# A change to a kernel

A Trainium2 kernel in Tile. Each change is traced through the code before it is run; then its result is given, and at the end why.

## The inputs

From the reference program:

~~~python
D_MODEL = 2048
BATCH = 1
SEQ = 256
DEPTH = 1
HYENA_WIDTH = 1024
CONV_WIDTH = 3
FILTER_EMB_DIM = 33
FILTER_HIDDEN = 64
DECAY_TARGET = 1e-2
FAST_DECAY_PCT = 0.3
SLOW_DECAY_PCT = 1.5
DECAY_SHIFT = 0.05
N_HEADS = 8
QK_NOPE_DIM = 128
QK_ROPE_DIM = 64
V_HEAD_DIM = 128
Q_LORA_RANK = 512
KV_LORA_RANK = 256
ROPE_THETA = 10000.0
Q_BLOCK = 128
ATTN_WIDTH = N_HEADS * V_HEAD_DIM
MIX_WIDTH = HYENA_WIDTH + ATTN_WIDTH
IN_PROJ_WIDTH = 3 * HYENA_WIDTH + Q_LORA_RANK + KV_LORA_RANK + QK_ROPE_DIM
D_FF = 5632
NORM_EPS = 1e-6
kernel_name = "hybrid_hyena_mla_convffn_sandwich"
_drawn_inputs = setup_inputs
def setup_inputs(seed: int = 0) -> dict:
    key = jax.random.key(seed)
    ks = jax.random.split(key, 32)
    f32 = jnp.float32
    def nrm(k, shape, scale):
        return jax.random.normal(k, shape, f32) * scale
    def gain(k, n):
        return 1.0 + 0.05 * jax.random.normal(k, (DEPTH, n), f32)
    return {
        "x": nrm(ks[0], (BATCH, SEQ, D_MODEL), 1.0),
        "pre_mix_gain": gain(ks[1], D_MODEL),
        "w_in": nrm(ks[2], (DEPTH, D_MODEL, IN_PROJ_WIDTH), D_MODEL ** -0.5),
        "hyena_conv_w": nrm(ks[3], (DEPTH, CONV_WIDTH, 3 * HYENA_WIDTH), CONV_WIDTH ** -0.5),
        "hyena_conv_b": nrm(ks[4], (DEPTH, 3 * HYENA_WIDTH), 0.02),
        "filt_w1": nrm(ks[5], (DEPTH, FILTER_EMB_DIM, FILTER_HIDDEN), FILTER_EMB_DIM ** -0.5),
        "filt_b1": nrm(ks[6], (DEPTH, FILTER_HIDDEN), 0.02),
        "filt_freq1": 1.0 + 0.1 * jax.random.normal(ks[7], (DEPTH, FILTER_HIDDEN), f32),
        "filt_w2": nrm(ks[8], (DEPTH, FILTER_HIDDEN, FILTER_HIDDEN), FILTER_HIDDEN ** -0.5),
        "filt_b2": nrm(ks[9], (DEPTH, FILTER_HIDDEN), 0.02),
        "filt_freq2": 1.0 + 0.1 * jax.random.normal(ks[10], (DEPTH, FILTER_HIDDEN), f32),
        "filt_w3": nrm(ks[11], (DEPTH, FILTER_HIDDEN, 2 * HYENA_WIDTH), FILTER_HIDDEN ** -0.5),
        "hyena_bias": nrm(ks[12], (DEPTH, HYENA_WIDTH), 0.5),
        "q_norm_gain": gain(ks[13], Q_LORA_RANK),
        "w_uq": nrm(ks[14], (DEPTH, Q_LORA_RANK, N_HEADS * (QK_NOPE_DIM + QK_ROPE_DIM)), Q_LORA_RANK ** -0.5),
        "kv_norm_gain": gain(ks[15], KV_LORA_RANK),
        "w_ukv": nrm(ks[16], (DEPTH, KV_LORA_RANK, N_HEADS * (QK_NOPE_DIM + V_HEAD_DIM)), KV_LORA_RANK ** -0.5),
        "hyena_out_gain": gain(ks[17], HYENA_WIDTH),
        "attn_out_gain": gain(ks[18], ATTN_WIDTH),
        "w_out": nrm(ks[19], (DEPTH, MIX_WIDTH, D_MODEL), MIX_WIDTH ** -0.5),
        "post_mix_gain": gain(ks[20], D_MODEL),
        "pre_ffn_gain": gain(ks[21], D_MODEL),
        "w_up": nrm(ks[22], (DEPTH, D_MODEL, 2 * D_FF), D_MODEL ** -0.5),
        "ffn_conv_w": nrm(ks[23], (DEPTH, CONV_WIDTH, D_FF), CONV_WIDTH ** -0.5),
        "ffn_conv_b": nrm(ks[24], (DEPTH, D_FF), 0.02),
        "w_down": nrm(ks[25], (DEPTH, D_FF, D_MODEL), D_FF ** -0.5),
        "post_ffn_gain": gain(ks[26], D_MODEL),
    }
def setup_inputs(seed=0):
    import zlib
    import numpy as np
    out = dict(_drawn_inputs(seed))
    spreads = {}
    factors = {'hyena_conv_b': 2.808, 'filt_b1': 3.223, 'ffn_conv_b': 5.011}
    for name, (base, spread) in spreads.items():
        noise = np.random.default_rng([zlib.crc32(name.encode()), seed]).standard_normal(out[name].shape)
        drawn = base * np.exp(spread * noise) if base else spread * noise
        out[name] = __import__('jax').numpy.asarray(drawn.astype(out[name].dtype))
    for name, factor in factors.items():
        out[name] = (out[name] * factor).astype(out[name].dtype)
    return out
~~~

## The kernel

This version passes the check below. Parts that the changes do not touch are left out, as marked.

~~~python
import math
from contextlib import ExitStack
import numpy as np
import concourse.bacc as bacc
import concourse.bass as bass
import concourse.tile as tile
from concourse import mybir
from concourse.bass_utils import run_bass_kernel_spmd
from concourse.masks import make_identity
F32 = mybir.dt.float32
F32R = mybir.dt.float32r
AF = mybir.ActivationFunctionType
ALU = mybir.AluOpType
AX = mybir.AxisListType
P = 128
D = 2048
S = 256
KD = D // P
HW = 1024
NH = 8
RQ = 512
RKV = 256
ROPE = 64
DFF = 5632
NF = DFF // P
EPS = 1e-6
EMB = 33
FH = 64
SCALE = (128 + ROPE) ** -0.5
MAGIC = 12582912.0
C1 = 6.28125
# ... lines 32 to 39 stand in the diff
V_HCB = 104
V_HBIAS = 128
V_QG = 136
V_KVG = 140
V_HG = 142
V_AG = 150
# ... lines 46 to 48 left out
def _body(ctx, tc, a):
# ... lines 50 to 52 left out
    const = ctx.enter_context(tc.tile_pool(name="const", bufs=1))
    wp = ctx.enter_context(tc.tile_pool(name="wp", bufs=4))
    psA = ctx.enter_context(tc.tile_pool(name="psA", bufs=4, space=bass.MemoryType.PSUM))
    psB = ctx.enter_context(tc.tile_pool(name="psB", bufs=4, space=bass.MemoryType.PSUM))
    def acc(name):
        return psA.tile([P, 512], F32, tag="acc", name=name)
    def mi(name):
        return psB.tile([P, 512], F32, tag="mi", name=name)
    vec = const.tile([P, V_ALL], F32, name="vec")
    ident = const.tile([P, P], F32, name="ident")
    ones = const.tile([P, P], F32, name="ones")
    neghalf = const.tile([P, 1], F32, name="neghalf")
    def vc(i):
        return vec[:, i : i + 1]
    def split(dst, src):
        nc.scalar.copy(dst[0], src)
        nc.vector.tensor_sub(dst[1], src, dst[0].bitcast(F32))
    def split_scaled(hi, lo, src, g):
        nc.scalar.activation(hi, src, AF.Copy, scale=g)
        nc.vector.scalar_tensor_tensor(lo, src, g, hi.bitcast(F32), op0=ALU.mult, op1=ALU.subtract)
    def mm3(ps, lh, ll, rh, rl, first, last):
        nc.tensor.matmul(ps, lhsT=lh, rhs=rh, start=first, stop=False)
        nc.tensor.matmul(ps, lhsT=lh, rhs=rl, start=False, stop=False)
        nc.tensor.matmul(ps, lhsT=ll, rhs=rh, start=False, stop=last)
    def wmm(ps, wh, wl, xt, first, last):
        nc.tensor.matmul(ps, lhsT=wh, rhs=xt, start=first, stop=False)
        nc.tensor.matmul(ps[:, :, 0, :], lhsT=wl, rhs=xt[:, :, 0, :], start=False, stop=last)
    def as4(ps):
        return ps.rearrange("p (b j t) -> p b j t", b=2, j=2)
# ... lines 82 to 85 left out
    def stage(src, n, name, pool=None):
        raw = wp.tile([P, 1024], F32, tag="raw", name=name)
        nc.sync.dma_start(raw[:, :n], src)
        pool = pool or wp
        h = pool.tile([P, 1024], F32R, tag="wh", name=name + "h")
        l = pool.tile([P, 1024], F32R, tag="wl", name=name + "l")
        split((h[:, :n], l[:, :n]), raw[:, :n])
        return h, l
    def rms_scale(ss, n, name, pool, bufs=4):
        v = pool.tile([P, 1], F32, tag="rv", name=name + "v", bufs=bufs)
        nc.vector.tensor_scalar(v, ss, 1.0 / n, EPS, op0=ALU.mult, op1=ALU.add)
        r = pool.tile([P, 1], F32, tag="rr", name=name + "r", bufs=bufs)
        nc.gpsimd.tensor_tensor(r, v, neghalf, op=ALU.pow)
        return r
    def bcast_rows(ps, r, b, pool, nm):
# ... lines 101 to 106 stand in the diff
    xTp = l_stack.enter_context(tc.tile_pool(name="xTp", bufs=1, side="left"))
    xT = [xTp.tile([P, 2, 2, P], F32R, name=f"xT{k}") for k in range(KD)]
    ya = [yp.tile([P, S], F32, name=f"ya{i}") for i in range(8)]
    yh = [yp.tile([P, S], F32, name=f"yh{i}") for i in range(8)]
    sqa = yp.tile([P, S], F32, name="sqa")
    sqh = yp.tile([P, S], F32, name="sqh")
    rbx = yp.tile([P, S], F32, name="rbx")
    rope = yp.tile([P, 2, 2, ROPE], F32, name="rope")
    tabk = [spec.tile([P, 2, 2, P], F32R, name=f"tabk{i}") for i in range(2)]
    tabf = [spec.tile([P, 2, 2, P], F32R, name=f"tabf{i}") for i in range(2)]
    tabi = [spec.tile([P, 2, 2, S], F32R, name=f"tabi{i}") for i in range(2)]
    h2 = spec.tile([FH, S], F32, name="h2")
    pre_stack = es()
    pre = pre_stack.enter_context(tc.tile_pool(name="pre", bufs=1, side="right"))
    x = a["x"]
    zT = pre.tile([EMB, S], F32, name="zT")
    fv = pre.tile([FH, 4], F32, name="fv")
# ... lines 124 to 166 stand in the diff
                                op0=ALU.add, op1=ALU.mult)
        kk = pre.tile([FH, S], F32, tag="skk", name=name + "k")
        nc.vector.tensor_scalar(kk, arg, 1.0 / (2 * math.pi), MAGIC, op0=ALU.mult, op1=ALU.add)
        nc.vector.tensor_scalar(kk, kk, -MAGIC, None, op0=ALU.add)
        for c in (C1, C2, C3):
# ... lines 172 to 196 stand in the diff
        sin2 = rope[:, b, 1, 32:64].unsqueeze(1).to_broadcast((P, n, 32))
        t = pool.tile([P, n, ROPE], F32, tag="rot", name="rot", bufs=2)
        nc.vector.tensor_tensor(dst, src, cosv, op=ALU.mult)
        nc.vector.tensor_tensor(t[:, :, 0:32], src[:, :, 32:64], sin1, op=ALU.mult)
# ... lines 201 to 240 stand in the diff
        pqs = [mi(f"q{g}{b}") for b in range(2)]
        for k in range(4):
            wh, wl = wq[k // 2]
            c = (k % 2) * 384
# ... lines 245 to 264 stand in the diff
        for h in range(2):
            for k in range(2):
                o = k * 512 + h * P
                mm3(kps[:, h * S : (h + 1) * S], wkv[0][:, o : o + P], wkv[1][:, o : o + P],
                    cT[4 + k][:, :, 0, :], cT[4 + k][:, :, 1, :], k == 0, k == 1)
        split(kT, kps)
        vps = mi(f"v{g}")
        for b in range(2):
            for k in range(2):
                o = k * 512 + 256
# ... lines 275 to 284 stand in the diff
                o = sc[:, b * S : (b + 1) * S]
                c = h * S + b * P
                mm3(o, qT[0][:, c : c + P], qT[1][:, c : c + P],
                    kT[0][:, h * S : (h + 1) * S], kT[1][:, h * S : (h + 1) * S], True, False)
                mm3(o, qr[0][:, b * P : (b + 1) * P], qr[1][:, b * P : (b + 1) * P],
                    kpr[h][0], kpr[h][1], False, True)
            mx = at.tile([P, 2], F32, tag="mx", name=f"mx{g}{h}", bufs=2)
            nc.vector.reduce_max(mx, sc.rearrange("p (b k) -> p b k", b=2), axis=AX.X)
            nc.vector.tensor_scalar(mx, mx, -SCALE, None, op0=ALU.mult)
            p = at.tile([P, 2, S], F32, tag="p", name=f"p{g}{h}", bufs=2)
            sm = at.tile([P, 2], F32, tag="sm", name=f"sm{g}{h}", bufs=2)
            for b in range(2):
                nc.scalar.activation(p[:, b, :], sc[:, b * S : (b + 1) * S], AF.Exp,
                                     bias=mx[:, b : b + 1], scale=SCALE, accum_out=sm[:, b : b + 1])
# ... lines 299 to 316 stand in the diff
                mm3(yps[:, 0:S], v[0][:, o : o + P], v[1][:, o : o + P],
                    ph[0][:, kb * S : (kb + 1) * S], ph[1][:, kb * S : (kb + 1) * S], kb == 0, kb == 1)
            i = 2 * g + h
            nc.scalar.copy(ya[i], yps[:, 0:S])
            square_sum(sqa, ya[i], i, "a")
    def square_sum(dst, y, i, nm):
        if i == 0:
            nc.gpsimd.tensor_tensor(dst, y, y, op=ALU.mult)
        else:
            t = yp.tile([P, S], F32, tag="sqt", name=f"sq{nm}{i}")
            nc.gpsimd.tensor_tensor(t, y, y, op=ALU.mult)
            nc.gpsimd.tensor_tensor(dst, dst, t, op=ALU.add)
    def conv3(dst, src, wv, bv):
        nc.scalar.activation(dst, src, AF.Identity, bias=vc(bv), scale=vc(wv + 1))
        nc.vector.scalar_tensor_tensor(dst[:, 1:], src[:, : S - 1], vc(wv), dst[:, 1:],
# ... lines 332 to 344 stand in the diff
            hw = hy.tile([P, 2, S], F32, tag=f"p{1 + par}", name=f"hw{i}{par}")
            nc.vector.tensor_mul(hw.rearrange("p d c -> p (d c)"), ph, win)
# ... lines 347 to 354 stand in the diff
                    hl[0][:, cs, :], hl[1][:, cs, :], True, True)
            eo.append(ps)
        o = hy.tile([P, 512], F32, tag="p1", name=f"Ko{i}")
        nc.scalar.mul(o, eo[1], 1.0 / S)
        K = [hy.tile([P, 2, S], F32, tag=f"K{ft}", name=f"K{i}{ft}") for ft in range(2)]
# ... lines 360 to 375 stand in the diff
            join(z, pss[c], hy, "jl", f"jl{i}{gi}{c}")
            nc.gpsimd.tensor_tensor(z, z, rbx, op=ALU.mult)
# ... lines 378 to 395 stand in the diff
            for cs in range(2):
                mm3(ps[:, cs * S : (cs + 1) * S], tabf[0][:, par, cs, :], tabf[1][:, par, cs, :],
                    uT[0][:, par, :], uT[1][:, par, :], True, True)
# ... lines 399 to 404 stand in the diff
        Y = []
        for ft in range(2):
            p1 = hy.tile([P, 2, S], F32, tag="p1", name=f"p1{i}{ft}")
            p2 = hy.tile([P, 2, S], F32, tag="p2", name=f"p2{i}{ft}")
            nc.vector.tensor_tensor(p1, PM[ft], K[ft][:, 0:1, :].to_broadcast((P, 2, S)), op=ALU.mult)
            nc.vector.tensor_tensor(p2, PM[ft], K[ft][:, 1:2, :].to_broadcast((P, 2, S)), op=ALU.mult)
            yv = PM[ft]
            if ft == 0:
                nc.gpsimd.tensor_tensor(yv[:, 0, :], p1[:, 0, :], p2[:, 1, :], op=ALU.subtract)
                nc.vector.tensor_tensor(yv[:, 1, :], p1[:, 1, :], p2[:, 0, :], op=ALU.add)
            else:
                nc.gpsimd.tensor_tensor(yv[:, 0, :], p1[:, 1, :], p2[:, 0, :], op=ALU.add)
                nc.vector.tensor_tensor(yv[:, 1, :], p1[:, 0, :], p2[:, 1, :], op=ALU.subtract)
# ... lines 418 to 423 stand in the diff
                for cs in range(2):
# ... lines 425 to 468 stand in the diff
    rb2 = hp.tile([P, S], F32, name="rb2")
    hn_stack = es()
    hnp = hn_stack.enter_context(tc.tile_pool(name="hnp", bufs=1, side="left"))
# ... lines 472 to 530 stand in the diff
            o = slice(c * 512, (c + 1) * 512)
            nc.vector.scalar_tensor_tensor(h[b][:, o], tmp[b][:, o], r1, h[b][:, o],
                                           op0=ALU.mult, op1=ALU.add)
            pt = acc(f"hT{b}{c}")
            for i in range(4):
                nc.tensor.transpose(pt[:, i * P : (i + 1) * P],
# ... lines 537 to 549 stand in the diff
    fpa = fpa_stack.enter_context(tc.tile_pool(name="fpa", bufs=1, side="right"))
    NFA = 12
    fT = [fpa.tile([P, 2, S], F32R, name=f"fT{k}") for k in range(NFA)]
    def up_tail(n, pg, pu):
        g = fq.tile([P, S], F32, tag="g", name=f"g{n}")
        u = fq.tile([P, S], F32, tag="u", name=f"u{n}")
        join(g, pg, fq, "jl", f"jg{n}")
        nc.gpsimd.tensor_tensor(g, g, rb2, op=ALU.mult)
        join(u, pu, fq, "jl", f"ju{n}")
        nc.gpsimd.tensor_tensor(u, u, rb2, op=ALU.mult)
        t = fq.tile([P, S], F32, tag="t", name=f"t{n}")
        conv3(t, g, V_FCW + 3 * n, V_FCB + n)
# ... lines 562 to 582 stand in the diff
            fT += [fpb.tile([P, 2, S], F32R, name=f"fT{k}") for k in range(NFA, NF)]
        pg, pu = as4(acc(f"pg{n}")), as4(mi(f"pu{n}"))
        chs = [stage(a["w_up"][n, kq], 1024, f"wup{n}{kq}") for kq in range(4)]
        for which, ps in ((0, pg), (1, pu)):
            for k in range(KD):
                wh, wl = chs[k // 4]
# ... lines 589 to 591 left out
    hn_stack.close()
    fin = ctx.enter_context(tc.tile_pool(name="fin", bufs=1, side="left"))
    gbf = fin.tile([P, D], F32, name="gbf")
    nc.gpsimd.dma_start(gbf, a["post_ffn_gain"].partition_broadcast(P))
    tmpf = [fin.tile([P, D], F32, name=f"tmpf{b}") for b in range(2)]
# ... lines 597 to 608 stand in the diff
    L = S
    t = np.linspace(0.0, 1.0, L, dtype=f32)[:, None]
    bands = (EMB - 1) // 2
    w = (f32(2.0 * math.pi) * np.arange(L, dtype=f32) / f32(L)).astype(f32)
# ... lines 613 to 618 left out
    win = (np.exp(-t * deltas[None, :]) + f32(0.05)).astype(f32)
    winb = win.copy()
    winb[0] = 0.0
    eo = np.concatenate([np.arange(0, L, 2), np.arange(1, L, 2)])
# ... lines 623 to 628 left out
    rope = np.stack([np.cos(ra), rs], 1).reshape(2, P, 2, ROPE).transpose(1, 0, 2, 3)
    i = np.arange(S, dtype=np.float64)
    half = math.pi * np.outer(2 * i + 1, 2 * i + 1) / 1024.0
# ... lines 632 to 648 left out
    wh = w_in[:, : 3 * HW].reshape(4, 4, P, 3, 4, 256)[:, :, :, [1, 2, 0]]
# ... lines 650 to 691 left out
~~~

## The check

Each version is built for the chip and then run in the instruction-level simulator with its race detector on. The run must end, and the outputs must be finite and agree with the reference within bounds. A version can fail by a data race, a semaphore race, a deadlock, NaN or inf, wrong values, a read of memory that it has not written, or a refusal by the build. The simulator fills memory that was never written with NaN and refuses most reads of bytes that still belong to an earlier tile. Tile gives a tile its slot at its first write; tiles of one tag take their slots in the order in which the code first writes them, while other ready work may be reordered; a deadlock over slots is found when the kernel is built.

## Change 1, to the kernel above

~~~diff
--- before.py
+++ after.py
@@ -32,8 +32,6 @@
 C2 = float(np.float32(np.round((2 * math.pi - C1) * 2.0**21) / 2.0**21))
 C3 = float(np.float32(2 * math.pi - C1 - C2))
 PI_LO = 3.1415925
-SEQ = ("I00 A0 K0 I01 B0 I02 C0 A1 H0 I10 B1 K1 I11 C1 A2 I12 B2 H1 I20 C2 A3 K2 I21 B3 I22 C3 H2 "
-       "I30 NA K3 I31 I32 H3").split()
 V_PREMIX = 0
 V_PREFFN = 16
 V_HCW = 32
@@ -101,6 +99,12 @@
         dg = pool.tile([P, P], F32, tag="dg", name=f"dg{nm}{b}", bufs=2)
         nc.vector.tensor_scalar(dg, ident, r, None, op0=ALU.mult)
         nc.tensor.matmul(ps[:, b * P : (b + 1) * P], lhsT=ones, rhs=dg, start=True, stop=True)
+    chains = []
+    def turn():
+        for c in list(chains):
+            if next(c, False) is False:
+                chains.remove(c)
+    make_identity(nc, ident)
     l_stack = es()
     yp = l_stack.enter_context(tc.tile_pool(name="yp", bufs=1, side="left"))
     spec = l_stack.enter_context(tc.tile_pool(name="spec", bufs=1, side="left"))
@@ -124,43 +128,43 @@
     fw1 = pre.tile([EMB, FH], F32, name="fw1")
     fw2 = pre.tile([FH, FH], F32, name="fw2")
     nc.scalar.dma_start(vec, a["vec"])
-    for t, nm in ((zT, "zT"), (fw1, "filt_w1"), (fv, "fvec"), (fw2, "filt_w2")):
-        nc.gpsimd.dma_start(t, a[nm])
-    make_identity(nc, ident)
     nc.vector.memset(ones, 1.0)
     nc.vector.memset(neghalf, -0.5)
     ssp = [pre.tile([P, 4], F32, name=f"ssp{b}") for b in range(2)]
-    pq = [acc("pq0"), mi("pq1")]
-    pk = [acc("pk0"), mi("pk1")]
-    for c in range(4):
-        xr = []
-        for b in range(2):
-            t = pre.tile([P, 512], F32, tag="xr", name=f"x{b}{c}", bufs=6)
+    xr = {}
+    def load_x(c):
+        for b in range(2):
+            t = pre.tile([P, 512], F32, tag="xr", name=f"x{b}{c}", bufs=8)
             nc.sync.dma_start(t, x[b * P : (b + 1) * P, c * 512 : (c + 1) * 512])
-            xr.append(t)
+            xr[b, c] = t
+    def turn_x(c):
         for k in range(4 * c, 4 * c + 4):
             pt = (acc if k % 2 else mi)(f"xt{k}")
             for b in range(2):
-                nc.tensor.transpose(pt[:, b * P : (b + 1) * P], xr[b][:, (k % 4) * P : (k % 4 + 1) * P], ident)
+                nc.tensor.transpose(pt[:, b * P : (b + 1) * P], xr[b, c][:, (k % 4) * P : (k % 4 + 1) * P], ident)
             src = pt[:, :S].rearrange("p (b t) -> p b t", b=2)
             split_scaled(xT[k][:, :, 0, :], xT[k][:, :, 1, :], src, vc(V_PREMIX + k))
-            wh, wl = stage(a["w_mla"][k], 832, f"wm{k}")
+    pq = [acc("pq0"), mi("pq1")]
+    pk = [acc("pk0"), mi("pk1")]
+    rx = []
+    def row_scales():
+        for c in range(4):
+            while (1, c) not in xr:
+                yield
             for b in range(2):
-                for ps, c0, c1 in ((pq[b], 0, 512), (pk[b], 512, 832)):
-                    mm3(ps[:, : c1 - c0], xT[k][:, b, 0, :], xT[k][:, b, 1, :],
-                        wh[:, c0:c1], wl[:, c0:c1], k == 0, k == KD - 1)
-        for b in range(2):
-            junk = pre.tile([P, 512], F32, tag="junk", name=f"jx{b}{c}", bufs=2)
-            nc.scalar.activation(junk, xr[b], AF.Square, accum_out=ssp[b][:, c : c + 1])
-    rx = []
-    for b in range(2):
-        ss = pre.tile([P, 1], F32, tag="ss", name=f"ss{b}", bufs=2)
-        nc.vector.reduce_sum(ss, ssp[b], axis=AX.X)
-        rx.append(rms_scale(ss, D, f"rx{b}", yp))
-    prb = mi("prb")
-    for b in range(2):
-        bcast_rows(prb, rx[b], b, pre, "x")
-    nc.scalar.copy(rbx, prb[:, :S])
+                junk = pre.tile([P, 512], F32, tag="junk", name=f"jx{b}{c}", bufs=2)
+                nc.scalar.activation(junk, xr[b, c], AF.Square, accum_out=ssp[b][:, c : c + 1])
+            yield
+        for b in range(2):
+            ss = pre.tile([P, 1], F32, tag="ss", name=f"ss{b}", bufs=2)
+            nc.vector.reduce_sum(ss, ssp[b], axis=AX.X)
+            rx.append(rms_scale(ss, D, f"rx{b}", yp))
+        yield
+        yield
+        prb = mi("prb")
+        for b in range(2):
+            bcast_rows(prb, rx[b], b, pre, "x")
+        nc.scalar.copy(rbx, prb[:, :S])
     def sin_layer(ps, i, name, h):
         arg = pre.tile([FH, S], F32, tag="sarg", name=name + "a")
         nc.vector.tensor_scalar(arg, ps, fv[:, 2 * i : 2 * i + 1], fv[:, 2 * i + 1 : 2 * i + 2],
@@ -172,25 +176,57 @@
             nc.vector.scalar_tensor_tensor(arg, kk, -c, arg, op0=ALU.mult, op1=ALU.add)
         nc.vector.tensor_scalar(arg, arg, PI_LO, -PI_LO, op0=ALU.min, op1=ALU.max)
         nc.scalar.activation(h, arg, AF.Sin)
-    p1 = mi("f1")
-    nc.tensor.matmul(p1[:FH, :S], lhsT=fw1, rhs=zT, start=True, stop=True)
-    h1 = pre.tile([FH, S], F32, name="h1")
-    sin_layer(p1[:FH, :S], 0, "s1", h1)
-    p2 = mi("f2")
-    nc.tensor.matmul(p2[:FH, :S], lhsT=fw2, rhs=h1, start=True, stop=True)
-    sin_layer(p2[:FH, :S], 1, "s2", h2)
-    nc.gpsimd.dma_start(rope, a["rope"])
-    for nm, dst, n in (("tab_k", tabk, 512), ("tab_f", tabf, 512), ("tab_i", tabi, 1024)):
-        raw = pre.tile([P, 1024], F32, tag="tabraw", name=nm, bufs=2)
-        nc.gpsimd.dma_start(raw[:, :n], a[nm])
-        split([t.rearrange("p a b c -> p (a b c)") for t in dst], raw[:, :n])
+    def filter_net():
+        for t, nm in ((zT, "zT"), (fw1, "filt_w1"), (fv, "fvec"), (fw2, "filt_w2"), (rope, "rope")):
+            nc.gpsimd.dma_start(t, a[nm])
+        yield
+        yield
+        p1 = mi("f1")
+        nc.tensor.matmul(p1[:FH, :S], lhsT=fw1, rhs=zT, start=True, stop=True)
+        h1 = pre.tile([FH, S], F32, name="h1")
+        sin_layer(p1[:FH, :S], 0, "s1", h1)
+        yield
+        raws = []
+        for nm, n in (("tab_k", 512), ("tab_f", 512), ("tab_i", 1024)):
+            raw = pre.tile([P, n], F32, name=nm)
+            nc.gpsimd.dma_start(raw, a[nm])
+            raws.append(raw)
+        yield
+        p2 = mi("f2")
+        nc.tensor.matmul(p2[:FH, :S], lhsT=fw2, rhs=h1, start=True, stop=True)
+        sin_layer(p2[:FH, :S], 1, "s2", h2)
+        yield
+        for raw, dst in zip(raws, (tabk, tabf, tabi)):
+            split([t.rearrange("p a b c -> p (a b c)") for t in dst], raw)
+            yield
+    load_x(0)
+    wm = {k: None for k in range(KD)}
+    def load_wm(k):
+        wm[k] = stage(a["w_mla"][k], 832, f"wm{k}")
+    load_wm(0)
+    load_x(1)
+    turn_x(0)
+    chains += [row_scales(), filter_net()]
+    for k in range(KD):
+        if k % 4 == 0 and k < 12:
+            turn_x(k // 4 + 1)
+        if k % 4 == 0 and k < 8:
+            load_x(k // 4 + 2)
+        if k + 1 < KD:
+            load_wm(k + 1)
+        wh, wl = wm[k]
+        for b in range(2):
+            for ps, c0, c1 in ((pq[b], 0, 512), (pk[b], 512, 832)):
+                mm3(ps[:, : c1 - c0], xT[k][:, b, 0, :], xT[k][:, b, 1, :],
+                    wh[:, c0:c1], wl[:, c0:c1], k == 0, k == KD - 1)
+        turn()
+    assert not chains
     pre_stack.close()
     hy = l_stack.enter_context(tc.tile_pool(name="hy", bufs=1, side="left"))
     at_stack = es()
     at = at_stack.enter_context(tc.tile_pool(name="at", bufs=1, side="right"))
     cT = [at.tile([P, 2, 2, P], F32R, name=f"cT{k}") for k in range(6)]
     kpr = [[at.tile([P, S], F32R, name=f"kpr{h}{j}") for j in range(2)] for h in range(2)]
-    st = {}
     def rotate(dst, src, b, n, pool):
         cosv = rope[:, b, 0, :].unsqueeze(1).to_broadcast((P, n, ROPE))
         sin1 = rope[:, b, 1, 0:32].unsqueeze(1).to_broadcast((P, n, 32))
@@ -201,40 +237,53 @@
         nc.vector.tensor_tensor(t[:, :, 32:64], src[:, :, 0:32], sin2, op=ALU.mult)
         nc.vector.tensor_add(dst, dst, t)
     def latents():
-        kpT = mi("kpT")
-        cps = [mi(f"cps{i}") for i in range(3)]
+        lat = []
         for b in range(2):
             tq = at.tile([P, 512], F32, tag="p", name=f"latq{b}", bufs=2)
             tk = at.tile([P, 320], F32, tag="qs", name=f"latk{b}", bufs=2)
             nc.scalar.activation(tq, pq[b], AF.Copy, scale=rx[b])
             nc.scalar.activation(tk, pk[b][:, 0:320], AF.Copy, scale=rx[b])
-            st[b] = tq, tk
-        for b in range(2):
-            tq, tk = st[b]
+            lat.append((tq, tk))
+        rr = []
+        krs = []
+        for b in range(2):
+            tq, tk = lat[b]
             ss = [at.tile([P, 1], F32, tag="lss", name=f"lss{b}{i}", bufs=4) for i in range(2)]
             j = at.tile([P, 512], F32, tag="qT0", name=f"lj{b}")
             nc.scalar.activation(j, tq, AF.Square, accum_out=ss[0])
             j = at.tile([P, 512], F32, tag="kT0", name=f"lj2{b}")
             nc.scalar.activation(j[:, 0:256], tk[:, 0:256], AF.Square, accum_out=ss[1])
-            rq = rms_scale(ss[0], RQ, f"rq{b}", at)
-            rk = rms_scale(ss[1], RKV, f"rk{b}", at)
-            kr = at.tile([P, 2, 2 * ROPE], F32, tag="kr", name=f"kr{b}")
-            nc.vector.memset(kr, 0.0)
+            rr.append((rms_scale(ss[0], RQ, f"rq{b}", at), rms_scale(ss[1], RKV, f"rk{b}", at)))
+        yield
+        for b in range(2):
+            tq, tk = lat[b]
+            nc.vector.tensor_scalar(tq, tq, rr[b][0], None, op0=ALU.mult)
+            nc.vector.tensor_scalar(tk[:, 0:256], tk[:, 0:256], rr[b][1], None, op0=ALU.mult)
+            kr = at.tile([P, 2, 2 * ROPE], F32, tag="kr", name=f"kr{b}", bufs=2)
+            nc.gpsimd.memset(kr, 0.0)
             rotate(kr[:, 0:1, 0:ROPE], tk[:, 256:320].unsqueeze(1), b, 1, at)
             nc.vector.tensor_copy(kr[:, 1, ROPE:], kr[:, 0, 0:ROPE])
-            nc.vector.tensor_scalar(tq, tq, rq, None, op0=ALU.mult)
-            nc.vector.tensor_scalar(tk[:, 0:256], tk[:, 0:256], rk, None, op0=ALU.mult)
-            for h in range(2):
-                nc.tensor.transpose(kpT[:, h * S + b * P : h * S + (b + 1) * P], kr[:, h, :], ident)
+            krs.append(kr)
+        yield
+        yield
+        cps = [mi(f"cps{i}") for i in range(3)]
+        for b in range(2):
+            tq, tk = lat[b]
             for k in range(6):
                 nc.tensor.transpose(cps[k // 2][:, (k % 2) * S + b * P : (k % 2) * S + (b + 1) * P],
                                     (tq if k < 4 else tk)[:, k % 4 * P : (k % 4 + 1) * P], ident)
         for k in range(6):
             src = cps[k // 2][:, (k % 2) * S : (k % 2 + 1) * S].rearrange("p (b t) -> p b t", b=2)
             split_scaled(cT[k][:, :, 0, :], cT[k][:, :, 1, :], src, vc(V_QG + k))
+        yield
+        kpT = mi("kpT")
+        for b in range(2):
+            for h in range(2):
+                nc.tensor.transpose(kpT[:, h * S + b * P : h * S + (b + 1) * P], krs[b][:, h, :], ident)
         for h in range(2):
             split(kpr[h], kpT[:, h * S : (h + 1) * S])
-    def attn_a(g):
+        yield
+    def attention(g):
         wq = [stage(a["w_uq"][g, j], 768, f"wuq{g}{j}") for j in range(2)]
         qT = [at.tile([P, 512], F32R, tag=f"qT{j}", name=f"qT{g}{j}") for j in range(2)]
         qr = [at.tile([P, S], F32R, tag=f"qr{j}", name=f"qr{g}{j}") for j in range(2)]
@@ -245,20 +294,15 @@
             for b in range(2):
                 mm3(pqs[b][:, 0:384], cT[k][:, b, 0, :], cT[k][:, b, 1, :],
                     wh[:, c : c + 384], wl[:, c : c + 384], k == 0, k == 3)
-        wkv = stage(a["w_ukv"][g], 1024, f"wkv{g}")
-        nT = mi(f"qnT{g}")
-        rT = mi(f"qrT{g}")
+        qss = []
         for b in range(2):
             pv = pqs[b][:, 0:384].rearrange("p (h c) -> p h c", h=2)
             qs = at.tile([P, 384], F32, tag="qs", name=f"qs{g}{b}", bufs=2)
             nc.scalar.copy(qs[:, 0:256].rearrange("p (h c) -> p h c", h=2), pv[:, :, 0:P])
             rotate(qs[:, 256:384].rearrange("p (h c) -> p h c", h=2), pv[:, :, P:], b, 2, at)
-            for h in range(2):
-                nc.tensor.transpose(nT[:, h * S + b * P : h * S + (b + 1) * P],
-                                    qs[:, h * P : (h + 1) * P], ident)
-            nc.tensor.transpose(rT[:, b * P : (b + 1) * P], qs[:, 256:384], ident)
-        split(qT, nT)
-        split(qr, rT[:, 0:S])
+            qss.append(qs)
+        yield
+        wkv = stage(a["w_ukv"][g], 1024, f"wkv{g}")
         kT = [at.tile([P, 512], F32R, tag=f"kT{j}", name=f"kT{g}{j}") for j in range(2)]
         v = [at.tile([P, 512], F32R, tag=f"v{j}", name=f"v{g}{j}") for j in range(2)]
         kps = mi(f"k{g}")
@@ -275,10 +319,19 @@
                 mm3(vps[:, b * S : (b + 1) * S], cT[4 + k][:, b, 0, :], cT[4 + k][:, b, 1, :],
                     wkv[0][:, o : o + 256], wkv[1][:, o : o + 256], k == 0, k == 1)
         split(v, vps)
-        st["a"] = (qT, qr, kT, v)
-    def attn_b(g):
-        qT, qr, kT, v = st["a"]
-        st["p"] = []
+        yield
+        nT = mi(f"qnT{g}")
+        rT = mi(f"qrT{g}")
+        for b in range(2):
+            for h in range(2):
+                nc.tensor.transpose(nT[:, h * S + b * P : h * S + (b + 1) * P],
+                                    qss[b][:, h * P : (h + 1) * P], ident)
+            nc.tensor.transpose(rT[:, b * P : (b + 1) * P], qss[b][:, 256:384], ident)
+        split(qT, nT)
+        split(qr, rT[:, 0:S])
+        yield
+        yield
+        ps = []
         for h in range(2):
             sc = mi(f"sc{g}{h}")
             for b in range(2):
@@ -299,18 +352,18 @@
             nc.vector.reciprocal(sm, sm)
             for b in range(2):
                 nc.vector.tensor_scalar(p[:, b, :], p[:, b, :], sm[:, b : b + 1], None, op0=ALU.mult)
-            st["p"].append(p)
-    def attn_c(g):
-        v = st["a"][3]
+            ps.append(p)
+            yield
+        yield
         for h in range(2):
-            p = st["p"][h]
             pT = mi(f"pT{g}{h}")
             for kb in range(2):
                 for b in range(2):
                     nc.tensor.transpose(pT[:, kb * S + b * P : kb * S + (b + 1) * P],
-                                        p[:, b, kb * P : (kb + 1) * P], ident)
+                                        ps[h][:, b, kb * P : (kb + 1) * P], ident)
             ph = [at.tile([P, 512], F32R, tag=f"ph{j}", name=f"ph{g}{h}{j}") for j in range(2)]
             split(ph, pT)
+            yield
             yps = mi(f"y{g}{h}")
             for kb in range(2):
                 o = kb * S + h * P
@@ -332,13 +385,18 @@
                                        op0=ALU.mult, op1=ALU.add)
         nc.vector.scalar_tensor_tensor(dst[:, : S - 1], src[:, 1:], vc(wv + 2), dst[:, : S - 1],
                                        op0=ALU.mult, op1=ALU.add)
+    cv = {}
+    spect = {}
     def filt(i):
         w3 = hy.tile([FH, 2, 256], F32, tag="w3", name=f"w3{i}")
         nc.gpsimd.dma_start(w3, a["w3"][i])
-        eo = []
+        wins = []
         for par in range(2):
             win = hy.tile([P, 512], F32, tag="win", name=f"win{i}{par}")
             nc.gpsimd.dma_start(win, a["window"][i, par])
+            wins.append(win)
+            if par == 0:
+                yield
             ph = mi(f"h3{i}{par}")
             nc.tensor.matmul(ph, lhsT=h2[:, par * P : (par + 1) * P], rhs=w3.rearrange("p d c -> p (d c)"),
                              start=True, stop=True)
@@ -347,8 +405,15 @@
             sd = hy.tile([P, 2, S], F32, tag=f"PM{par}", name=f"sd{i}{par}")
             nc.gpsimd.tensor_tensor(sd[:, 0, :], hw[:, 0, :], hw[:, 1, :], op=ALU.add)
             nc.gpsimd.tensor_tensor(sd[:, 1, :], hw[:, 0, :], hw[:, 1, :], op=ALU.subtract)
+            wins[par] = sd
+            yield
+        eo = []
+        for par in range(2):
+            sd = wins[par]
             hl = [hy.tile([P, 2, S], F32R, tag=f"Y{par}{j}", name=f"sd{i}{par}{j}") for j in range(2)]
             split(hl, sd)
+            yield
+            yield
             ps = mi(f"K{i}{par}")
             for cs in range(2):
                 mm3(ps[:, cs * S : (cs + 1) * S], tabk[0][:, par, cs, :], tabk[1][:, par, cs, :],
@@ -360,16 +425,8 @@
         for ft, op in ((0, ALU.add), (1, ALU.subtract)):
             nc.vector.scalar_tensor_tensor(K[ft].rearrange("p c n -> p (c n)"), eo[0], 1.0 / S, o,
                                            op0=ALU.mult, op1=op)
-        st["K"] = K
-    def hyena_in(i, gi):
-        pss = [as4(acc(f"hi{i}{gi}{c}")) for c in range(2)]
-        for kq in range(4):
-            wh, wl = stage(a["w_hy"][i, gi, kq], 1024, f"why{i}{gi}{kq}")
-            for kk in range(4):
-                k = kq * 4 + kk
-                for c in range(2):
-                    o = kk * 256 + c * P
-                    wmm(pss[c], wh[:, o : o + P], wl[:, o : o + P], xT[k], k == 0, k == KD - 1)
+        spect[i] = K
+    def hyena_tail(i, gi, pss):
         tgt = (1, 2, 0)[gi]
         for c in range(2):
             z = hy.tile([P, S], F32, tag="z", name=f"z{i}{gi}{c}", bufs=2)
@@ -378,18 +435,24 @@
             t = hy.tile([P, S], F32, tag=f"cv{gi}{c}", name=f"cv{i}{gi}{c}")
             ch = tgt * 8 + 2 * i + c
             conv3(t, z, V_HCW + 3 * ch, V_HCB + ch)
-            st[("cv", gi, c)] = t
+            cv[i, gi, c] = t
             if gi == 1:
-                nc.vector.tensor_mul(t, t, st[("cv", 0, c)])
+                nc.vector.tensor_mul(t, t, cv[i, 0, c])
     def hyena_conv(i):
-        K = st["K"]
+        while (i, 1, 1) not in cv:
+            yield
+        yield
+        yield
+        us = [cv[i, 1, c] for c in range(2)]
         uT = [hy.tile([P, 2, S], F32R, tag=f"uT{j}", name=f"uT{i}{j}") for j in range(2)]
         pt = mi(f"uTp{i}")
         for par in range(2):
             for c in range(2):
                 nc.tensor.transpose(pt[:, par * S + c * P : par * S + (c + 1) * P],
-                                    st[("cv", 1, c)].rearrange("p (t e) -> p e t", e=2)[:, par, :], ident)
+                                    us[c].rearrange("p (t e) -> p e t", e=2)[:, par, :], ident)
         split([t.rearrange("p a b -> p (a b)") for t in uT], pt)
+        yield
+        yield
         eo = []
         for par in range(2):
             ps = mi(f"AB{i}{par}")
@@ -399,6 +462,7 @@
             eo.append(ps)
         o = hy.tile([P, 512], F32, tag="p1", name=f"ABo{i}")
         nc.scalar.copy(o, eo[1])
+        K = spect[i]
         PM = [hy.tile([P, 2, S], F32, tag=f"PM{ft}", name=f"PM{i}{ft}") for ft in range(2)]
         for ft, op in ((0, ALU.add), (1, ALU.subtract)):
             nc.vector.tensor_tensor(PM[ft].rearrange("p c n -> p (c n)"), eo[0], o, op=op)
@@ -418,6 +482,11 @@
             y = [hy.tile([P, 2, S], F32R, tag=f"Y{ft}{j}", name=f"Y{i}{ft}{j}") for j in range(2)]
             split(y, yv)
             Y.append(y)
+            yield
+        yield
+        yield
+        while (i, 2, 1) not in cv:
+            yield
         for c in range(2):
             ps = mi(f"yc{i}{c}")
             for ft in range(2):
@@ -425,44 +494,89 @@
                     mm3(ps[:, 0:S], Y[ft][0][:, cs, c * P : (c + 1) * P], Y[ft][1][:, cs, c * P : (c + 1) * P],
                         tabi[0][:, ft, cs, :], tabi[1][:, ft, cs, :], ft + cs == 0, ft + cs == 2)
             n = 2 * i + c
-            u = st[("cv", 1, c)]
-            nc.vector.scalar_tensor_tensor(u, u, vc(V_HBIAS + n), ps[:, 0:S], op0=ALU.mult, op1=ALU.add)
-            nc.vector.tensor_mul(yh[n], u, st[("cv", 2, c)])
+            nc.vector.scalar_tensor_tensor(us[c], us[c], vc(V_HBIAS + n), ps[:, 0:S], op0=ALU.mult, op1=ALU.add)
+            nc.vector.tensor_mul(yh[n], us[c], cv[i, 2, c])
             square_sum(sqh, yh[n], n, "h")
+        yield
     def channel_norm(sq, ys, gv, mix, nm):
-        rb = mi(f"rb{nm}")
         ps = mi(f"css{nm}")
         for b in range(2):
             nc.tensor.matmul(ps[:, b : b + 1], lhsT=sq[:, b * P : (b + 1) * P], rhs=ones[:, 0:1],
                              start=True, stop=True)
-        for b in range(2):
-            r = rms_scale(ps[:, b : b + 1], 1024, f"rn{nm}{b}", mixp)
-            bcast_rows(rb, r, b, mixp, "n" + nm)
+        r = [rms_scale(ps[:, b : b + 1], 1024, f"rn{nm}{b}", mixp) for b in range(2)]
+        yield
+        rb = mi(f"rb{nm}")
+        for b in range(2):
+            bcast_rows(rb, r[b], b, mixp, "n" + nm)
         for i in range(8):
             nc.vector.scalar_tensor_tensor(ys[i], ys[i], vc(gv + i), rb[:, 0:S], op0=ALU.mult, op1=ALU.mult)
             split((mix[i][:, 0, :], mix[i][:, 1, :]), ys[i])
-    latents()
-    seq = SEQ
     mix_stack = es()
-    for s in seq:
-        if s == "NA":
-            at_stack.close()
-            mixp = mix_stack.enter_context(tc.tile_pool(name="mixp", bufs=1, side="right"))
-            mix = [mixp.tile([P, 2, S], F32R, name=f"mix{k}") for k in range(KD)]
-            channel_norm(sqa, ya, V_AG, mix[0:8], "a")
-        elif s[0] == "K":
-            filt(int(s[1]))
-        elif s[0] == "A":
-            attn_a(int(s[1]))
-        elif s[0] == "B":
-            attn_b(int(s[1]))
-        elif s[0] == "C":
-            attn_c(int(s[1]))
-        elif s[0] == "I":
-            hyena_in(int(s[1]), int(s[2]))
-        else:
-            hyena_conv(int(s[1]))
-    channel_norm(sqh, yh, V_HG, mix[8:16], "h")
+    def attention_chain():
+        nonlocal mixp, mix
+        yield from latents()
+        for g in range(4):
+            yield from attention(g)
+            yield
+        yield
+        at_stack.close()
+        mixp = mix_stack.enter_context(tc.tile_pool(name="mixp", bufs=1, side="right"))
+        mix = [mixp.tile([P, 2, S], F32R, name=f"mix{k}") for k in range(KD)]
+        yield from channel_norm(sqa, ya, V_AG, mix[0:8], "a")
+    mixp = mix = None
+    def hyena_chain():
+        for i in range(4):
+            yield from filt(i)
+            yield from hyena_conv(i)
+        yield from channel_norm(sqh, yh, V_HG, mix[8:16], "h")
+    att = attention_chain()
+    chains += [att, hyena_chain()]
+    next(att)
+    for i in range(4):
+        for gi in range(3):
+            pss = [as4(acc(f"hi{i}{gi}{c}")) for c in range(2)]
+            for kq in range(4):
+                wh, wl = stage(a["w_hy"][i, gi, kq], 1024, f"why{i}{gi}{kq}")
+                for kk in range(4):
+                    k = kq * 4 + kk
+                    for c in range(2):
+                        o = kk * 256 + c * P
+                        wmm(pss[c], wh[:, o : o + P], wl[:, o : o + P], xT[k], k == 0, k == KD - 1)
+                turn()
+            hyena_tail(i, gi, pss)
+    assert att not in chains
+    def row_units(wname, nk, half, lT, ps, hold, held, extra=None):
+        for k in range(nk):
+            w = stage(a[wname][half, k], 1024, f"{wname}{half}{k}", extra if k == nk - 1 else None)
+            for b in range(2):
+                if b == 1 and k >= nk - hold:
+                    held.append((k, w))
+                    continue
+                for c in range(2):
+                    row_emit(ps[b][c], lT, k, b, w, c, nk)
+            yield
+    def row_emit(ps, lT, k, b, w, c, nk):
+        mm3(ps, lT[k][:, 0, b * P : (b + 1) * P], lT[k][:, 1, b * P : (b + 1) * P],
+            w[0][:, c * 512 : (c + 1) * 512], w[1][:, c * 512 : (c + 1) * 512], k == 0, k == nk - 1)
+    def row_finish(ps, half, b, c, gain, tmp, ssq, pool):
+        o = half * 1024 + c * 512
+        j = pool.tile([P, 512], F32, tag="junk", name=f"j{half}{b}{c}", bufs=1)
+        nc.scalar.activation(j, ps[b][c], AF.Square, accum_out=ssq[b][:, half * 2 + c : half * 2 + c + 1])
+        nc.vector.tensor_mul(tmp[b][:, o : o + 512], ps[b][c], gain[:, o : o + 512])
+    def row_banks(new, nm):
+        return [[new(f"{nm}{b}{c}") for c in range(2)] for b in range(2)]
+    def row_r(ssq, n, nm, pool):
+        ss = pool.tile([P, 1], F32, tag="rss", name=nm + "ss", bufs=2)
+        nc.vector.reduce_sum(ss, ssq, axis=AX.X)
+        return rms_scale(ss, n, nm, pool)
+    psw = row_banks(acc, "wo0")
+    units = row_units("w_out", KD, 0, mix, psw, 0, None)
+    for _ in range(8):
+        next(units)
+        turn()
+    print("left", len(chains))
+    while chains:
+        turn()
     l_stack.close()
     hp = ctx.enter_context(tc.tile_pool(name="hp", bufs=1, side="left"))
     h = [hp.tile([P, D], F32, name=f"h{b}") for b in range(2)]
@@ -472,59 +586,19 @@
     hnT = [hnp.tile([P, 2, 2, P], F32R, name=f"hnT{k}") for k in range(KD)]
     pm_stack = es()
     pm = pm_stack.enter_context(tc.tile_pool(name="pm", bufs=1, side="left"))
-    up0 = pm_stack.enter_context(tc.tile_pool(name="up0", bufs=4, side="left"))
+    up0 = pm_stack.enter_context(tc.tile_pool(name="up0", bufs=5, side="left"))
+    gbm = pm.tile([P, D], F32, name="gbm")
+    nc.gpsimd.dma_start(gbm, a["post_mix_gain"].partition_broadcast(P))
     for b in range(2):
         nc.gpsimd.dma_start(h[b], x[b * P : (b + 1) * P, :])
-    def row_matmul(wname, lT, nk, gain, tmp, ssq, pool, hook, post, hold=4):
-        for half in range(2):
-            new = acc if half == 0 else mi
-            ps = [[new(f"{wname}{half}{b}{c}") for c in range(2)] for b in range(2)]
-            def emit(k, b, w, c):
-                mm3(ps[b][c], lT[k][:, 0, b * P : (b + 1) * P], lT[k][:, 1, b * P : (b + 1) * P],
-                    w[0][:, c * 512 : (c + 1) * 512], w[1][:, c * 512 : (c + 1) * 512],
-                    k == 0, k == nk - 1)
-            def finish(b, c):
-                o = half * 1024 + c * 512
-                j = pool.tile([P, 512], F32, tag="junk", name=f"j{wname}{half}{b}{c}", bufs=2)
-                nc.scalar.activation(j, ps[b][c], AF.Square,
-                                     accum_out=ssq[b][:, half * 2 + c : half * 2 + c + 1])
-                nc.vector.tensor_mul(tmp[b][:, o : o + 512], ps[b][c], gain[:, o : o + 512])
-            held = []
-            for k in range(nk):
-                w = stage(a[wname][half, k], 1024, f"{wname}{half}{k}")
-                for c in range(2):
-                    emit(k, 0, w, c)
-                if half == 1 and k >= nk - hold:
-                    held.append((k, w))
-                else:
-                    for c in range(2):
-                        emit(k, 1, w, c)
-            if half == 0:
-                for b in range(2):
-                    for c in range(2):
-                        finish(b, c)
-                continue
-            hook()
-            for c in range(2):
-                finish(0, c)
-            post(0)
-            for c in range(2):
-                for k, w in held:
-                    emit(k, 1, w, c)
-                finish(1, c)
-            post(1)
-    def row_r(ssq, n, nm, pool):
-        ss = pool.tile([P, 1], F32, tag="rss", name=nm + "ss", bufs=2)
-        nc.vector.reduce_sum(ss, ssq, axis=AX.X)
-        return rms_scale(ss, n, nm, pool)
-    gbm = pm.tile([P, D], F32, name="gbm")
-    nc.gpsimd.dma_start(gbm, a["post_mix_gain"].partition_broadcast(P))
     tmp = [pm.tile([P, D], F32, name=f"tmp{b}") for b in range(2)]
     ssq = [pm.tile([P, 4], F32, name=f"ssq{b}") for b in range(2)]
     ss2 = [pm.tile([P, 4], F32, name=f"ss2{b}") for b in range(2)]
-    first = []
-    def up_hook():
-        first.extend(stage(a["w_up"][0, kq], 1024, f"wup0{kq}", up0) for kq in range(4))
+    for _ in units:
+        pass
+    for b in range(2):
+        for c in range(2):
+            row_finish(psw, 0, b, c, gbm, tmp, ssq, pm)
     def post_mix(b):
         r1 = row_r(ssq[b], D, f"r1{b}", pm)
         for c in range(4):
@@ -537,13 +611,39 @@
                                     h[b][:, c * 512 + i * P : c * 512 + (i + 1) * P], ident)
             for i in range(4):
                 k = 4 * c + i
-                split_scaled(hnT[k][:, b, 0, :], hnT[k][:, b, 1, :], pt[:, i * P : (i + 1) * P],
-                             vc(V_PREFFN + k))
+                src = pt[:, i * P : (i + 1) * P]
+                if i % 2:
+                    hg = pm.tile([P, P], F32, tag="hg", name=f"hg{b}{k}", bufs=4)
+                    nc.scalar.activation(hnT[k][:, b, 0, :], src, AF.Copy, scale=vc(V_PREFFN + k))
+                    nc.scalar.activation(hg, src, AF.Copy, scale=vc(V_PREFFN + k))
+                    nc.gpsimd.tensor_tensor(hnT[k][:, b, 1, :], hg, hnT[k][:, b, 0, :].bitcast(F32),
+                                            op=ALU.subtract)
+                else:
+                    split_scaled(hnT[k][:, b, 0, :], hnT[k][:, b, 1, :], src, vc(V_PREFFN + k))
+            yield
+    def squares2(b):
         for c in range(4):
-            j = pm.tile([P, 512], F32, tag="junk", name=f"j2{b}{c}", bufs=2)
+            j = pm.tile([P, 512], F32, tag="junk", name=f"j2{b}{c}", bufs=1)
             nc.scalar.activation(j, h[b][:, c * 512 : (c + 1) * 512], AF.Square,
                                  accum_out=ss2[b][:, c : c + 1])
-    row_matmul("w_out", mix, KD, gbm, tmp, ssq, pm, up_hook, post_mix)
+    HOLD = 5
+    held = []
+    psw = row_banks(mi, "wo1")
+    for k, _ in enumerate(row_units("w_out", KD, 1, mix, psw, HOLD, held, up0)):
+        if k == KD - HOLD - 2:
+            first = [stage(a["w_up"][0, kq], 1024, f"wup0{kq}", up0) for kq in range(4)]
+    for c in range(2):
+        row_finish(psw, 1, 0, c, gbm, tmp, ssq, pm)
+    chain = post_mix(0)
+    for i, (c, (k, w)) in enumerate((c, kw) for c in range(2) for kw in held):
+        row_emit(psw[1][c], mix, k, 1, w, c, KD)
+        if i == HOLD - 1:
+            row_finish(psw, 1, 1, 0, gbm, tmp, ssq, pm)
+        if i % 2 and i > 4:
+            next(chain, None)
+    row_finish(psw, 1, 1, 1, gbm, tmp, ssq, pm)
+    for _ in chain:
+        pass
     mix_stack.close()
     fpa_stack = es()
     fq = fpa_stack.enter_context(tc.tile_pool(name="fq", bufs=2, side="right"))
@@ -562,21 +662,32 @@
         nc.scalar.activation(t, t, AF.Gelu_apprx_tanh)
         nc.vector.tensor_mul(u, u, t)
         split((fT[n][:, 0, :], fT[n][:, 1, :]), u)
-    pg, pu = as4(acc("pg0")), as4(mi("pu0"))
+    pgu = [as4(acc("pg0")), as4(mi("pu0"))]
+    def first_tile(b, k):
+        wh, wl = first[k // 4]
+        for which in range(2):
+            o = (k % 4) * 256 + which * P
+            ps = pgu[which]
+            nc.tensor.matmul(ps[:, b], lhsT=wh[:, o : o + P], rhs=hnT[k][:, b], start=k == 0, stop=False)
+            nc.tensor.matmul(ps[:, b, 0, :], lhsT=wl[:, o : o + P], rhs=hnT[k][:, b, 0, :],
+                             start=False, stop=k == KD - 1)
+    chain = post_mix(1)
+    for k in range(KD):
+        first_tile(0, k)
+        if k >= 6 and k % 3 == 0:
+            next(chain, None)
+    for _ in chain:
+        pass
+    for k in range(KD):
+        first_tile(1, k)
     prb2 = mi("prb2")
     for b in range(2):
-        for which, ps in ((0, pg), (1, pu)):
-            for k in range(KD):
-                wh, wl = first[k // 4]
-                o = (k % 4) * 256 + which * P
-                nc.tensor.matmul(ps[:, b], lhsT=wh[:, o : o + P], rhs=hnT[k][:, b], start=k == 0, stop=False)
-                nc.tensor.matmul(ps[:, b, 0, :], lhsT=wl[:, o : o + P], rhs=hnT[k][:, b, 0, :],
-                                 start=False, stop=k == KD - 1)
-        r2 = row_r(ss2[b], D, f"r2{b}", pm)
-        bcast_rows(prb2, r2, b, pm, "2")
+        squares2(b)
+    for b in range(2):
+        bcast_rows(prb2, row_r(ss2[b], D, f"r2{b}", pm), b, pm, "2")
     nc.scalar.copy(rb2, prb2[:, :S])
+    up_tail(0, *pgu)
     pm_stack.close()
-    up_tail(0, pg, pu)
     for n in range(1, NF):
         if n == 4:
             fpb = fpa_stack.enter_context(tc.tile_pool(name="fpb", bufs=1, side="right"))
@@ -597,12 +708,27 @@
     ssf = [fin.tile([P, 4], F32, name=f"ssf{b}") for b in range(2)]
     def post_ffn(b):
         r = row_r(ssf[b], D, f"rf{b}", fin)
-        for c in range(4):
+        for c in (2, 3, 0, 1):
             o = slice(c * 512, (c + 1) * 512)
-            nc.vector.scalar_tensor_tensor(tmpf[b][:, o], tmpf[b][:, o], r, h[b][:, o],
-                                           op0=ALU.mult, op1=ALU.add)
-            nc.scalar.dma_start(out[b * P : (b + 1) * P, o], tmpf[b][:, o])
-    row_matmul("w_down", fT, NF, gbf, tmpf, ssf, fin, lambda: None, post_ffn)
+            t = tmpf[b][:, o]
+            if c == 2:
+                nc.scalar.activation(t, t, AF.Copy, scale=r)
+                nc.gpsimd.tensor_tensor(t, t, h[b][:, o], op=ALU.add)
+            else:
+                nc.vector.scalar_tensor_tensor(t, t, r, h[b][:, o], op0=ALU.mult, op1=ALU.add)
+            nc.sync.dma_start(out[b * P : (b + 1) * P, o], t)
+    for half in range(2):
+        psd = row_banks(acc if half == 0 else mi, f"wd{half}")
+        held = []
+        for _ in row_units("w_down", NF, half, fT, psd, 4 * half, held):
+            pass
+        for b in range(2):
+            for c in range(2):
+                for k, w in held if b else ():
+                    row_emit(psd[1][c], fT, k, 1, w, c, NF)
+                row_finish(psd, half, b, c, gbf, tmpf, ssf, fin)
+            if half:
+                post_ffn(b)
     fpa_stack.close()
 def _tables():
     f32 = np.float32
~~~

### Trace

1. Hunks in order.
- `SEQ` is removed; `chains`/`turn()` are added; `make_identity` moves up.
- Prologue: `xr` goes to bufs 8; `row_scales` and `filter_net` become generators inside the `w_mla` loop; the tables get their own tiles. Touches `acc`/`mi` (4 slots each), `wh`/`wl` (4).
- `latents`, `attention`, `filt`, `hyena_conv`, `channel_norm` become generators. Touches tags `p`, `qs`, `kr`, `win`, `p1`, `p2`, `PM*`, `Y*`, `K*`, `cv*`, `mi`.
- The main loop has 48 `turn()` calls and `assert att not in chains`.
- `row_units` splits `w_out`; half 0 starts before `l_stack.close()`.
- `up0` goes to bufs 5 with `HOLD = 5`; `hg` is new; `first_tile` and `squares2` move.
- The `w_down` tail is rewritten; stores go to `nc.sync`.

2. Prologue chains. `load_x` runs for c=0,1 before the loop, c=2 at k=0 and c=3 at k=4; eight tiles fill eight slots. `turn_x(1)` runs at k=0, `turn_x(2)` at k=4, `turn_x(3)` at k=8, each after its load. `row_scales`: c0 at k=0, c1 at k=1, c2 at k=2, spins at k=3, c3 at k=4, `rx` at k=5, `prb` at k=7 and ends. `filter_net` has 8 yields and ends at k=8, so `assert not chains` holds. `pq`, `pk` hold 2 `acc` and 2 `mi`; `xt`, `f1`, `f2`, `prb` each have their readers written in the same step.

3. Does `att` end within 48 turns? `latents` has 5 yields. `attention` has 1+1+2+2+1+2 = 9, plus 1 in the chain, so 10 per g. Then 1 yield, then 1 in `channel_norm`: 5+40+1+1 = 47 yields, 48 calls to `next`. `next(att)` is call 1, so turn t is call t+1 and the chain ends at turn 47. A bare yield gives None, which is not False. The assertion holds. `mixp` opens at turn 46.

4. Hyena chain timing. `filt` has 1+1+1+4 = 7 yields. For i=0: turns 1 to 7, `K` at turn 8, which then spins because `cv[0,1,1]` comes after turn 8. Yields at 9, 10; `uT` at 11; `AB` and ft 0 at 13; ft 1 at 14; yields 15, 16; `yc` at 17. For i=1: `filt` 18 to 24, `K` 25, `uT` 27, `AB` 29, ft 1 at 30, `yc` at 33. The period is 16 turns; the main loop needs 12 per i.

5. Can `cv` be overwritten before it is read? The `hy` pool has bufs=1 and the tag is `f"cv{gi}{c}"`, one slot for all i. Tails: (1,0) after turn 16, (1,1) after turn 20, (1,2) after 24, (2,0) after 28, (2,1) after 32. `cv[0,1,c]` and `cv[0,2,c]` are last read at turn 17, before 20 and 24. `cv[1,1,c]` is written after turn 20 and last read at turn 33 by `nc.vector.scalar_tensor_tensor(us[c], us[c], vc(V_HBIAS + n), ...)`. `hyena_tail(2, 1)` writes `cv[2,1,c]` after turn 32, ahead of that reader in the code. These are distinct tiles, so no data is lost; the new tile waits for the slot until the turn-33 readers finish.

6. Is that wait a cycle? The first write of `cv[2,1,0]` is the ScalarE `activation` in `conv3`. It needs the release of `cv[1,1,0]`, which needs `yc10`: an `mi` slot, `Y`, `tabi`, `cv[1,2,0]`. `Y` was split at turns 29 and 30. `cv[1,2,c]` was written after turn 24. The `mi` slot for `yc10` depends on earlier `mi` tiles, whose readers are attention or hyena work with no `cv[2,1]` input. Ready work may be reordered, so `yc10` can run and free the slot. No cycle at i=1. The `z` tiles (bufs 2) of tail (2,1) simply wait.

7. i=2. `filt(2)` 34 to 40, `K` 41, `uT` 43, `AB` 45, `yc` at 49. Main: (2,2) after 36, (3,0) after 40, (3,1) after 44, (3,2) after 48. `cv[3,1,0]` waits for `yc20`. It holds `z310`; `z311` takes the other slot; `cv[3,1,1]` waits for `yc21`. `z320` waits, so `hi320`/`hi321` keep two `acc` slots. `yc2*` needs `Y`, `mi` and `cv[2,2,c]`, written after 36 once `cv[1,2]` is released at turn 33. None of it uses `acc`, `z` or `wp`. Does an earlier `mi` tile depend on the stalled tails? `cssa`, `rba` (turns 46, 47) read `sqa`, `ya` and write `mix`; they are independent of `cv`. `mixp` reuses `at` space after attention readers, which need `wp` tiles written by turn 37, all ahead of the stall. This closes.

8. Other one-slot tags. `win01`'s DMA follows the turn-2 reader of `win00` in the code. `K{ft}` of i+1 is written after the ft-1 readers of i. `sd` (`PM0`, `PM1`), `hl` (`Y**`), `o` (`p1`) are all used in chain order. In `latents`, `tq` holds `p` and `tk` holds `qs` until the `cps` transposes, before attention 0 writes them. `pq1`, `pk1` are released by the copies in `next(att)`, so three `cps` fit beside `h300`, whose reader is in its own step. `p` of g is read at calls 8 and 9 of the group, before g+1. `pT`, `yps` alternate with immediate readers.

9. `w_out` half 0. i=3: `filt` 50 to 56, `K` 57, `uT` 59, `AB` 61, `yc` 65, then `channel_norm` h at 66 and 67. `mix[8:16]` is evaluated at turn 66, after `mix` is set. The first eight units read `mix[0..7]`, written at turn 47. `psw` takes all four `acc` slots, which needs `hi32*` released: tails (3,1), (3,2) proceed after `yc2*`. The remaining chain uses only `mi`. Units 8 to 15 follow `mix[8:16]`. Tags `rv`/`rr` in `mixp` see four tiles in four slots; `dg` has immediate readers.

10. Half 1. Held are k=11..15; k=11..14 take the four `wp` slots, k=15 goes to `up0`. `first` is staged at `k == 9`: four tiles plus one fill `bufs=5`. `raw` stays in `wp` and is released at each split. `row_finish(psw,1,1,0)` at i=4 follows k=15, c=0. Each `ps[b][c]` is its own bank, started at k=0. `post_mix(0)` reads `ssq[0]` after all four columns are written.

11. `first_tile`: b=0 runs k=0..15 completely before b=1 starts with `start=True` in the same bank. The Trainium skill, PSUM — Partial Sum Buffer, states that this clears bits and leaves data, so b=0's finished sums remain. `pg0` holds one `acc`; `hT1*` rotate through three. `hg` lets GpSimd read SBUF only; its float32r output rests on builder lines that are left out. `squares2` precedes `row_r(ss2[b])`.

12. `w_down`: hold is 0 for half 0 and 4 for half 1, matching four `wp` slots. `post_ffn(b)` follows both finishes of b.

13. Space. `pre` grows by about 6 KiB; `up0` grows by 8 KiB while `junk` falls by 2 and `hg` adds 2. At the `pm` stage: `wp` 48, `h` 16, `hnT` 32, `up0` 40, `gbm` 8, `tmp` 16, `mix` 32, about 202 KiB with small tiles and `vec`, under about 208.

14. No certain fault was found. The riskiest access is the write of `cv[3,1,c]` ahead of `yc2*` in the code; it closes because `ps = mi(f"yc{i}{c}")` needs nothing behind the stalled tails. A slot deadlock at build is the likeliest failure, a space or operand refusal next. The version is expected to pass.

Verdict before the run: it passes the check (chance of passing: 62 in 100).

### Result

The version passed the check.

## Why change 1 passed

A near version read memory that it had not written, or went out of bounds:

~~~text
RuntimeError: Attempt to read data for sbuf tensor yh6_114 (id: 40) accessed memory that's uninitialized
~~~

From that version to this one:

~~~diff
--- before.py
+++ after.py
@@ -513,5 +513,4 @@
             split((mix[i][:, 0, :], mix[i][:, 1, :]), ys[i])
     mix_stack = es()
-    box = {}
     def attention_chain():
         nonlocal mixp, mix
@@ -530,6 +529,7 @@
             yield from filt(i)
             yield from hyena_conv(i)
-    att, hyc = attention_chain(), hyena_chain()
-    chains += [att, hyc]
+        yield from channel_norm(sqh, yh, V_HG, mix[8:16], "h")
+    att = attention_chain()
+    chains += [att, hyena_chain()]
     next(att)
     for i in range(4):
@@ -574,12 +574,7 @@
     for _ in range(8):
         next(units)
-        if hyc not in chains and "nh" not in box:
-            box["nh"] = 1
-            chains.append(channel_norm(sqh, yh, V_HG, mix[8:16], "h"))
         turn()
-    while chains or "nh" not in box:
-        if "nh" not in box:
-            box["nh"] = 1
-            chains.append(channel_norm(sqh, yh, V_HG, mix[8:16], "h"))
+    print("left", len(chains))
+    while chains:
         turn()
     l_stack.close()
~~~

`channel_norm(sqh, yh, V_HG, mix[8:16], "h")` reads all eight `yh` tiles. The rule comes from the code and the check: `turn()` fixes the order in which instructions are written, and a read of a tile with no write written ahead of it finds bytes that the tile has not written.

The hyena chain needs 16 turns per i against 12 in the main loop, so it runs late. `nc.vector.tensor_mul(yh[n], us[c], cv[i, 2, c])` writes `yh[6]` and `yh[7]` only at turn 65. The line `yield from channel_norm(sqh, yh, V_HG, mix[8:16], "h")` stands after the `hyena_conv` loop in the same generator, so the norm runs at turns 66 and 67, behind those writes.

In the near version the guard `hyc not in chains` stood only in the loop over the eight units (turns 49 to 56), where it never held. The following `while chains or "nh" not in box:` appended the norm under `if "nh" not in box:` alone. At turn 57 it summed `sqh` with six of eight squares. At turn 58 `scalar_tensor_tensor(ys[i], ys[i], vc(gv + i), ...)` walked `yh`: 0 to 5 were written by turn 49, and 6 was the first unwritten. The message names that tile, `yh6_114`; it does not name the instruction, so this reader is the likely one. Behaviour on the chip: not run.

The trace in hindsight. Step 9 decided it: `yc` at 65, the norm at 66 and 67. Step 14 ranked `cv[3,1,c]` riskier.

False steps:
- Step 5, "last read at turn 33 by" `scalar_tensor_tensor`: the last reader is `tensor_mul(yh[n], us[c], ...)`, same turn.
- Step 7, "None of it uses `acc`, `z` or `wp`": `cv[2,2,c]` comes from all three, through tiles written before the stalled ones.
- Step 13, "`pre` grows by about 6 KiB": 4 KiB; two more `xr` slots, tables 8 KiB before and after.

Step 11's float32r GpSimd output was left open, and step 13's total rested on the unprinted `V_ALL`. The pass settles both, and the slot deadlock; the first for build and simulator only.

To carry over. When stages become generators advanced by a shared `turn()`, count the turn of each tile's first write and of its first read. Check that a consumer of a chain's outputs is chained after it, or guarded by its end at every place where it can be started.
